# A change to a kernel

A Trainium2 kernel in Tile. Each change is traced through the code before it is run; then its result is given, and at the end why.

## The inputs

From the reference program:

~~~python
D_MODEL = 1024
BATCH = 1
SEQ = 2048
DEPTH = 1
DEC_BATCH = 8
DEC_SEQ = 8
PAST_LEN = 16384
PAGE_SIZE = 128
MIX_DIM = 2 * D_MODEL
CONV_WIDTH = 4
SSD_DIM = D_MODEL
SSD_HEADDIM = 64
SSD_HEADS = SSD_DIM // SSD_HEADDIM
SSD_GROUPS = 4
SSD_HPG = SSD_HEADS // SSD_GROUPS
SSD_STATE = 128
SSD_CONV_DIM = SSD_DIM + 2 * SSD_GROUPS * SSD_STATE
SSD_CHUNK = 128
LRU_DIM = D_MODEL // 2
LRU_BLOCKS = 8
LRU_BLOCK_DIM = LRU_DIM // LRU_BLOCKS
LRU_C = 8.0
S5_DIM = D_MODEL // 2
S5_GROUP = 16
S5_NGROUPS = S5_DIM // S5_GROUP
S5_STATE = 64
EPS = 1e-6
OFF_XBC = SSD_DIM
OFF_DT = OFF_XBC + SSD_CONV_DIM
OFF_LRU = OFF_DT + SSD_HEADS
OFF_LRU_G = OFF_LRU + LRU_DIM
OFF_S5 = OFF_LRU_G + LRU_DIM
OFF_S5_G = OFF_S5 + S5_DIM
IN_DIM = OFF_S5_G + S5_DIM
SPLITS = (OFF_XBC, OFF_DT, OFF_LRU, OFF_LRU_G, OFF_S5, OFF_S5_G)
kernel_name = "hymba_ssd_rglru_s5_step"
_first_inputs = setup_inputs
_narrow_inputs = setup_inputs
~~~

The reference program's inputs, by name, type and shape:

~~~text
x_prompt: float32 [1, 2048, 1024]
x_sample: float32 [8, 8, 1024]
state_ssd: float32 [1, 8, 16, 64, 128]
state_ssd_conv: float32 [1, 8, 3, 2048]
state_lru: float32 [1, 8, 512]
state_lru_conv: float32 [1, 8, 3, 512]
state_s5_re: float32 [1, 8, 32, 64]
state_s5_im: float32 [1, 8, 32, 64]
norm_g: float32 [1, 1024]
w_in: float32 [1, 1024, 5136]
ssd_conv_w: float32 [1, 4, 2048]
ssd_conv_b: float32 [1, 2048]
ssd_dt_bias: float32 [1, 16]
ssd_a_log: float32 [1, 16]
ssd_d: float32 [1, 16]
ssd_norm_g: float32 [1, 1024]
lru_conv_w: float32 [1, 4, 512]
lru_conv_b: float32 [1, 512]
lru_wa: float32 [1, 8, 64, 64]
lru_ba: float32 [1, 512]
lru_wx: float32 [1, 8, 64, 64]
lru_bx: float32 [1, 512]
lru_lambda: float32 [1, 512]
s5_lambda_re: float32 [1, 32, 64]
s5_lambda_im: float32 [1, 32, 64]
s5_log_dt: float32 [1, 32]
s5_b_re: float32 [1, 32, 64, 16]
s5_b_im: float32 [1, 32, 64, 16]
s5_c_re: float32 [1, 32, 16, 64]
s5_c_im: float32 [1, 32, 16, 64]
s5_d: float32 [1, 512]
s5_glu_w: float32 [1, 512, 512]
s5_glu_b: float32 [1, 512]
w_out: float32 [1, 2048, 1024]
final_norm_g: float32 [1024]
~~~

## The kernel

This version passes the check below. Parts that the changes do not touch are left out, as marked.

~~~python
from contextlib import ExitStack, contextmanager
import concourse.bass as bass
import concourse.tile as tile
from concourse import mybir
from concourse._compat import with_exitstack
from concourse.masks import make_identity
F32 = mybir.dt.float32
F16 = mybir.dt.float16
BF16 = mybir.dt.bfloat16
I32 = mybir.dt.int32
AF = mybir.ActivationFunctionType
ALU = mybir.AluOpType
AX = mybir.AxisListType.X
PSUM = bass.MemoryType.PSUM
DRAM = bass.MemoryType.DRAM
SEQ, DB, DS = 2048, 8, 8
NS = DB * DS
T = SEQ + NS
D = 1024
KD = 8
EPS = 1e-6
SG = 512
SEGS = [(0, SG), (SG, SG), (2 * SG, SG), (3 * SG, SG), (SEQ, NS)]
TT_ = [(i * 128, 128) for i in range(16)] + [(SEQ, NS)]
OFF_DT = 3072
NCH = 16
XSC = 2.0 ** 10
XDT = 1
B_LRU, B_LRUG, B_S5, B_S5G = 24, 28, 32, 36
# ... lines 30 to 39 left out
):
    nc = tc.nc
    V, A, G, P, S = nc.vector, nc.scalar, nc.gpsimd, nc.tensor, nc.sync
    const = ctx.enter_context(tc.tile_pool(name="const", bufs=1))
    dram = ctx.enter_context(tc.tile_pool(name="dram", bufs=1, space=DRAM))
    xpool = ctx.enter_context(tc.tile_pool(name="xs", bufs=8))
    wp = ctx.enter_context(tc.tile_pool(name="wp", bufs=6))
    tmp = ctx.enter_context(tc.tile_pool(name="tmp", bufs=2))
    st = ctx.enter_context(tc.tile_pool(name="st", bufs=2))
    pmm = ctx.enter_context(tc.tile_pool(name="pmm", bufs=3, space=PSUM))
# ... lines 50 to 53 left out
    id32 = const.tile([128, 128], F32, name="id32")
# ... lines 55 to 60 left out
    G.affine_select(out=bmask, in_=ones[:NS, :NS].rearrange("p (b t) -> p b t", b=DB), pattern=[[-DS, DB], [0, DS]],
                    compare_op=ALU.is_ge, fill=0.0, base=0, channel_multiplier=1)
    G.affine_select(out=bmask, in_=bmask, pattern=[[DS, DB], [0, DS]],
                    compare_op=ALU.is_ge, fill=0.0, base=DS - 1, channel_multiplier=-1)
    bmf = bmask.rearrange("p b t -> p (b t)")
# ... lines 66 to 68 left out
    A.activation(out=warm, in_=ones[:, 0:1], func=AF.Sqrt)
    cols = const.tile([128, NCOL], F32, name="cols")
    hcols = const.tile([128, NCOL], F32, name="hcols")
    def col(nm, i, src=cols):
        c = COL[nm] + i
        return src[:, c:c + 1]
    def rsqrt_of(out, v, n, scale=1.0, width=1, keep=lambda i: i):
        bufs = 1 if width > 2 else 2
        r0 = tmp.tile([128, width], F32, name="rs0", tag=f"rs0_{width}", bufs=bufs)
        r1 = tmp.tile([128, width], F32, name="rs1", tag=f"rs1_{width}", bufs=bufs)
        keep(A.activation(out=r0[:n], in_=v, func=AF.Sqrt, bias=eps[:n]))
        def rest():
            keep(V.reciprocal(out=r0[:n], in_=r0[:n]))
            keep(V.tensor_tensor(r1[:n], r0[:n], r0[:n], op=ALU.mult))
            keep(V.scalar_tensor_tensor(r1[:n], v, EPS, r1[:n], op0=ALU.add, op1=ALU.mult))
            keep(V.tensor_scalar(r1[:n], r1[:n], -0.5 * scale, 1.5 * scale, op0=ALU.mult, op1=ALU.add))
            keep(V.tensor_tensor(out, r0[:n], r1[:n], op=ALU.mult))
        return rest
    def pow2_bits(out, src, k):
        V.tensor_scalar(out.bitcast(I32), src.bitcast(I32), -1.0, float(k << 23), op0=ALU.mult, op1=ALU.add)
    def exponent(out, src):
        V.tensor_scalar(out, src, 2.0 ** -100, None, op0=ALU.max)
        V.tensor_scalar(out.bitcast(I32), out.bitcast(I32), 0x7F800000, None, op0=ALU.bitwise_and)
    def root_exponent(out, src):
        V.tensor_scalar(out.bitcast(I32), src.bitcast(I32), 0.5, float(4 << 23), op0=ALU.mult, op1=ALU.max)
        V.tensor_scalar(out.bitcast(I32), out.bitcast(I32), 0x7F800000, None, op0=ALU.bitwise_and)
# ... lines 95 to 99 left out
        V.tensor_scalar(k, r, 1.4426950408889634, None, op0=ALU.mult)
        V.tensor_scalar(k, k, 12582912.0, None, op0=ALU.add)
# ... lines 102 to 108 left out
        V.scalar_tensor_tensor(out, p, 1.0, k, op0=ALU.add, op1=ALU.mult)
# ... lines 110 to 115 left out
        V.tensor_scalar(az, u, 2.0, None, op0=ALU.add)
        V.reciprocal(out=az, in_=az)
        V.tensor_tensor(u, u, az, op=ALU.mult)
        V.tensor_tensor(s2, u, u, op=ALU.mult)
# ... lines 120 to 123 left out
        V.scalar_tensor_tensor(u, u, 2.0, az, op0=ALU.mult, op1=ALU.mult)
        V.scalar_tensor_tensor(out, z, 0.0, u, op0=ALU.max, op1=ALU.add)
# ... lines 126 to 132 left out
    def bcast_scales(sq, k0, k1, k2=None, tag="sc", bufs=10, acc=(pss, "s")):
        m = tmp.tile([128, 1], F32, name="sc_m", tag=tag + "_m")
        out = tmp.tile([128, 4], F32, name="sc_out", tag=tag + "_out", bufs=bufs)
        ps = bank(*acc, "ps_sc")[:, 0:1]
        P.matmul(ps, lhsT=ones, rhs=sq, start=True, stop=True)
# ... lines 138 to 144 left out
        V.tensor_tensor(m, m, m, op=ALU.mult)
        return m
    class Block:
        def __init__(self, c0):
            self.done = None
            self.age = 0
            self.left = False
            self.mx = tmp.tile([128, 1], F32, name="w_mx", tag="w_mx", bufs=4)
            self.r = wp.tile([128, KD, 128], F32, name="w32", tag="w32", bufs=2)
            S.dma_start(out=self.r, in_=w_blk[c0])
            self.w = wp.tile([128, 2, KD, 128], F16, name="whl", tag="whl")
            if len(WB) < NMAX:
                V.tensor_reduce(self.mx, self.r.rearrange("p k c -> p (k c)"), axis=AX, op=ALU.max, apply_absolute_value=True)
                squared(self.mx)
            else:
                A.activation(out=self.w[:, 1].bitcast(BF16), in_=self.r, func=AF.Square, accum_out=self.mx)
            if len(WB) < 6:
                self.finish((pss, "s"))
        def finish(self, acc=(pmm, "mm")):
            if self.done is None:
                w = self.w
                su = bcast_scales(self.mx, 204, 244, 243, acc=acc)
                A.activation(out=w[:, 0], in_=self.r, func=AF.Copy, scale=su[:, 0:1])
                V.scalar_tensor_tensor(w[:, 1], self.r, su[:, 0:1], w[:, 0], op0=ALU.mult, op1=ALU.subtract)
                self.done = w, su[:, 1:2], su[:, 2:3]
            return self.done
# ... lines 171 to 185 left out
        for c0 in W_ORDER[len(WB):len(WB) + n]:
# ... lines 187 to 197 left out
        ps = bank(pmm, "mm", "ps_mm")
# ... lines 199 to 203 left out
    def seg_tile(tag, name, s, pool, w=SG, bufs=None, wsmp=NS):
        if s == 4:
            return pool.tile([128, wsmp], F32, name=name + "s", tag=tag + "s", bufs=2 if pool is st else 1)
        return pool.tile([128, w], F32, name=name, tag=tag, bufs=bufs)
    xsm = const.tile([128, 2, KD, NS], F16, name="xsm")
    XH[4], XL[4] = xsm[:, 0], xsm[:, 1]
    XT = {}
    def x_load(s, xp, os=None):
        s0, sn = SEGS[s]
# ... lines 213 to 223 left out
    def x_first(xp):
# ... lines 225 to 228 left out
        def sq(i):
            ss = tmp.tile([128, 1], F32, name="ss2", tag="ss2", bufs=4)
            rs = tmp.tile([128, 1], F32, name="rs2", tag="rs2", bufs=4)
            hl = xp.tile([128, 2, D], F16, name="xhl", tag="xhl", bufs=4)
# ... lines 233 to 238 left out
        def rstd(i):
# ... lines 240 to 243 left out
        def low(i):
            xt, hl, rs = tl[i][:3]
# ... lines 246 to 278 left out
    def x_split(s, xp):
        s0, sn = SEGS[s]
# ... lines 281 to 284 left out
        for o2 in range(0, sn, 256):
            os = [o for o in (o2, o2 + 128) if o < sn]
            m = len(os)
            ss = tmp.tile([128, 2], F32, name="ss2", tag="ss2", bufs=4)
            rs = tmp.tile([128, 2], F32, name="rs2", tag="rs2", bufs=4)
            hls = [xp.tile([128, 2, D], F16, name="xhl", tag="xhl", bufs=4) for _ in os]
            for i, o in enumerate(os):
                xt = XT[s0 + o]
                sq = st.tile([128, D], BF16, name="xsq", tag="yhl", bufs=3)
# ... lines 294 to 296 left out
            for i, o in enumerate(os):
                xt, hl, r = XT[s0 + o], hls[i], rs[:n, i:i + 1]
# ... lines 299 to 309 left out
    class Tail:
        def __init__(self, b):
            self.halo = None
            self.t27 = tails[:, b, :].rearrange("p (a b) -> p a b", b=3)
# ... lines 314 to 325 left out
        A.activation(out=raw[:, 3:SG + 3], in_=ps, func=AF.Copy, scale=un)
# ... lines 327 to 329 left out
    def conv(out, raw, s, w, b):
# ... lines 331 to 334 left out
        else:
            o = out
            tap = [raw[:, j:j + SG] for j in range(4)]
        A.activation(out=o, in_=tap[0], func=AF.Identity, scale=w[0], bias=b)
        for j in range(1, 4):
            V.scalar_tensor_tensor(o, tap[j], w[j], o, op0=ALU.mult, op1=ALU.add)
    def gate(ps, un2, s):
        n = SEGS[s][1]
        th = seg_tile("th", "th", s, st)
        pz = seg_tile("pz", "pz", s, st)
# ... lines 345 to 388 stand in the diff
    SSD_ORD = [(0,), (1,), (2, 4), (3,)]
    dt_all = const.tile([128, 17, 16], F32, name="dt_all")
    nacum = const.tile([128, 17, 16], F32, name="nacum")
    te = const.tile([128, 17, 16], F32, name="te")
    dec = const.tile([128, 16, 16], F32, name="dec")
    decs = const.tile([128, 8, 16], F32, name="decs")
    hd = const.tile([128, 3, 16], F32, name="hd")
# ... lines 396 to 401 stand in the diff
        dtb, nega, dd16 = (hd[:, i, :] for i in range(3))
        exp_acc(nega, nega, [128, 16], tmp, "ex16")
        V.tensor_scalar(nega, nega, -1.0, None, op0=ALU.mult)
        d2 = dd16.rearrange("p (j e) -> p j e", e=2)
        V.tensor_copy(dpair[0:64], d2[0:64, :, 0])
        V.tensor_copy(dpair[64:128], d2[64:128, :, 1])
        w = dp.tile([128, KD, 16], F32, name="wdt")
        S.dma_start(out=w, in_=w_dt)
        mx = tmp.tile([128, 4], F32, name="w_mx", tag="w_mx4")
# ... lines 411 to 413 left out
        A.activation(out=w16[:, :, 0:16], in_=w, func=AF.Copy, scale=su[:, 0:1])
# ... lines 415 to 417 left out
        un = dp.tile([128, 1], F32, name="dtun")
        V.tensor_copy(un, su[:, 1:2])
        DT.update(dtb=dtb, nega=nega, w16=w16, d32=d32, un=un)
    def dt_seg(s):
        w16, d32 = DT["w16"], DT["d32"]
        s0, sn = SEGS[s]
# ... lines 424 to 435 left out
    def dt_finish(dp):
        dtb, nega, d32, un = (DT[x] for x in ("dtb", "nega", "d32", "un"))
        z = dp.tile([128, 17, 16], F32, name="dtz")
        V.tensor_tensor(z, d32[:, :, 0:16], d32[:, :, 16:32], op=ALU.add)
        V.scalar_tensor_tensor(z, z, un, dtb.unsqueeze(1).to_broadcast([128, 17, 16]), op0=ALU.mult, op1=ALU.add)
        softplus(dt_all, z, [128, 17, 16], dp, "spd")
        V.tensor_tensor(z, dt_all, nega.unsqueeze(1).to_broadcast([128, 17, 16]), op=ALU.mult)
        return z
    def dt_sums(dp, dta):
        tri = dp.tile([128, 128], F32, name="tri")
# ... lines 446 to 452 stand in the diff
        flat = dta[:, 0:16, :].rearrange("p c h -> p (c h)")
        ps = bank(pss, "g", "ps_dt")
        P.matmul(ps[:, 0:256], lhsT=tri, rhs=flat, start=True, stop=True)
        P.matmul(ps[:, 256:512], lhsT=stri, rhs=flat, start=True, stop=True)
        V.tensor_scalar(nacum[:, 0:16, :].rearrange("p c h -> p (c h)"), ps[:, 0:256], -1.0, None, op0=ALU.mult)
        A.activation(out=te[:, 0:16, :].rearrange("p c h -> p (c h)"), in_=ps[:, 256:512], func=AF.Exp)
        ps = bank(pss, "y", "ps_dt")
        P.matmul(ps[:, 0:256], lhsT=ones, rhs=flat, start=True, stop=True)
        A.activation(out=dec.rearrange("p c h -> p (c h)"), in_=ps[:, 0:256], func=AF.Exp)
        dtm = dp.tile([NS, 8, 16], F32, name="dtm", tag="spdu", bufs=1)
        V.tensor_tensor(dtm, dta[:NS, 16, :].unsqueeze(1).to_broadcast([NS, 8, 16]),
                        bmask[:, :, 0].unsqueeze(2).to_broadcast([NS, 8, 16]), op=ALU.mult)
        ps = bank(pss, "s", "ps_dt")
        P.matmul(ps[:NS, 0:16], lhsT=tri_s, rhs=dta[:NS, 16, :], start=True, stop=True)
        P.matmul(ps[:NS, 16:32], lhsT=stri_s, rhs=dta[:NS, 16, :], start=True, stop=True)
        V.tensor_scalar(nacum[:NS, 16, :], ps[:NS, 0:16], -1.0, None, op0=ALU.mult)
        A.activation(out=te[:NS, 16, :], in_=ps[:NS, 16:32], func=AF.Exp)
        ps = bank(pss, "g", "ps_dt")
        P.matmul(ps[:, 0:128], lhsT=ones[:NS, :], rhs=dtm.rearrange("p b h -> p (b h)"), start=True, stop=True)
        A.activation(out=decs.rearrange("p b h -> p (b h)"), in_=ps[:, 0:128], func=AF.Exp)
    def dt_rows(sc):
        at = sc.tile([128, 2, 128], F32, name="at", tag="yg5", bufs=2)
        ps = bank(ptp, "tp", "ps_tp")
        for a in range(2):
            P.transpose(ps[:, a * 128:(a + 1) * 128], nacum[:, 8 * a:8 * a + 8, :].rearrange("p c h -> p (c h)"), id32)
# ... lines 478 to 506 stand in the diff
        tp = bank(ptp, "tp", "ps_tp")
        for j in range(2):
            P.transpose(tp[:n, j * 128:(j + 1) * 128], xs[j][:, q0:q0 + n], id32)
        P.transpose(tp[:n, 256:384], BT[:, q0:q0 + n], id32)
        xdt = sp.tile([128, 4, 64], F32, name="xdt", tag="xdt")
        xw = sp.tile([128, 4, 64], F32, name="xw", tag="xw")
        bs = sp.tile([128, 128], F32, name="bs", tag="bs")
        V.tensor_tensor(xdt[:n], tp[:n, 0:256].rearrange("p (h e) -> p h e", h=4),
                        dt_all[:n, c, 4 * g:4 * g + 4].unsqueeze(2).to_broadcast([n, 4, 64]), op=ALU.mult)
        A.copy(bs[:n], tp[:n, 256:384])
        G.tensor_tensor(xw[:n], xdt[:n], te[:n, c, 4 * g:4 * g + 4].unsqueeze(2).to_broadcast([n, 4, 64]), op=ALU.mult)
        return xdt, xw, bs
    def ssd_chunk(sp, g, xs, BT, CT, c, H):
        q0 = (c * 128) % SG
        bcq = sp.tile([128, 4, 128], F32, name="bcq", tag="bcq")
        S.dma_start(out=bcq, in_=aT[c, 4 * g:4 * g + 4, :].unsqueeze(0).to_broadcast([128, 4, 128]))
        xdt, xw, bs = transposed(sp, xs, BT, q0, 128, g, c)
# ... lines 524 to 530 stand in the diff
                P.matmul(o[h], lhsT=xdt[:, h, :], rhs=m[:, h, :], start=True, stop=(c == 0))
            if c:
                for h in (2 * j, 2 * j + 1):
                    P.matmul(o[h], lhsT=H[:, h, :], rhs=ce[:, h, :], start=False, stop=True)
        ps = bank(pss, "s", "ps_s")
        P.matmul(ps[:, 0:256], lhsT=bs, rhs=xw.rearrange("p h e -> p (h e)"), start=True, stop=True)
        hn = sp.tile([128, 4, 64], F32, name="hst", tag="hst")
# ... lines 538 to 547 left out
    def ssd_sample(sp, g, xs, BT, CT):
        n = NS
        bcq = sp.tile([128, 4, 128], F32, name="bcq", tag="bcq")
        S.dma_start(out=bcq[:, :, :n], in_=aTs[4 * g:4 * g + 4, :].unsqueeze(0).to_broadcast([128, 4, n]))
        hbs = []
        for q in range(2):
            hb = sp.tile([128, 4, 4, 64], F32, name="hb", tag="hb", bufs=2)
            S.dma_start(out=hb, in_=ssd_st[g, :, 4 * q:4 * q + 4])
# ... lines 556 to 562 stand in the diff
                h = 2 * j + e
                P.matmul(yp[64 * e:64 * e + 64, 0:n], lhsT=xdt[:n, h, :], rhs=m[:n, h, :n], start=True, stop=False)
            for b in range(8):
                for e in range(2):
                    h = 2 * j + e
                    P.matmul(yp[64 * e:64 * e + 64, 8 * b:8 * b + 8], lhsT=hbs[b // 4][:, b % 4, h, :],
                             rhs=ce[:, h, 8 * b:8 * b + 8], start=False, stop=(b == 7))
            V.scalar_tensor_tensor(xs[j], xs[j], dpair[:, 2 * g + j:2 * g + j + 1], yp[:, 0:n], op0=ALU.mult, op1=ALU.add)
        for q in range(2):
            hb = hbs[q]
            bm = sp.tile([NS, 4, 128], F32, name="bm", tag="bm", bufs=1)
            G.tensor_tensor(bm, bs[:n].unsqueeze(1).to_broadcast([n, 4, 128]),
                            bmask[:, 4 * q:4 * q + 4, 0].unsqueeze(2).to_broadcast([n, 4, 128]), op=ALU.mult)
            G.tensor_tensor(hb, hb, decs[:, 4 * q:4 * q + 4, 4 * g:4 * g + 4].unsqueeze(3).to_broadcast([128, 4, 4, 64]), op=ALU.mult)
            for i in range(2):
                ps = bank(pss, "s", "ps_s")
                for b in range(2):
                    P.matmul(ps[:, 256 * b:256 * b + 256], lhsT=bm[:, 2 * i + b, :], rhs=xw[:n].rearrange("p h e -> p (h e)"),
                             start=True, stop=True)
# ... lines 582 to 596 stand in the diff
            w, un, _ = ws[i]
            b = blks[i]
            raw = conv_raw(in_proj(w, s), un, s, tls[i], stS[:, b, :])
            if s == 3:
                w_ahead()
            x = seg_tile("xxbc"[i] + str(i % 2), "x", s, sx if i < 2 else sp, SG, 5 if i < 2 else 2)
            conv(x, raw, s, [col("sconv_w", 16 * j + b, hcols) for j in range(4)], col("sconv_b", b, hcols))
            th = seg_tile("th", "th", s, st)
            A.activation(out=th, in_=x, func=AF.Tanh)
            V.scalar_tensor_tensor(x, th, 1.0, x, op0=ALU.add, op1=ALU.mult)
            return x
        def gated(j, s, y):
# ... lines 609 to 624 stand in the diff
            for i in range(4):
                for s in segs:
                    xb[s].append(channels(i, s))
            for s in segs:
                x0, x1, BT, CT = xb[s]
                if s == 4:
                    ssd_sample(sp, g, (x0, x1), BT, CT)
                else:
                    for c in range(4 * s, 4 * s + 4):
                        H = ssd_chunk(sp, g, (x0, x1), BT, CT, c, H)
            if 3 in segs:
                S.dma_start(out=o_ssd_p[g], in_=H)
                done()
# ... lines 638 to 646 stand in the diff
        nl = lp.tile([128, 4], F32, name="nl")
        c = COL["lru_lam"]
        V.tensor_scalar(nl, cols[:, c:c + 4], -1.0, None, op0=ALU.mult)
        softplus(cf, nl, [128, 4], lp, "spl")
# ... lines 651 to 659 left out
    def emit_lru(lp, blocks):
        for b in blocks:
            bd = BD[b]
            wx, wg = WB[B_LRU + b], WB[B_LRUG + b]
            row = Row(8 + b, wg)
# ... lines 665 to 669 left out
            for grp in LRU_ORD:
                L = []
                for s in grp:
# ... lines 673 to 698 left out
                    sq = A.activation(out=vw(a2), in_=av, func=AF.Square)
# ... lines 700 to 706 left out
                for s, t, ti, xr, a, vw in L:
# ... lines 708 to 719 left out
                    else:
                        G.tensor_tensor(ti, ti, t, op=ALU.mult)
                        hs = ti
                        V.tensor_tensor_scan(hs, a, ti, hs_prev[:, SG - 1:SG] if s else 0.0, op0=ALU.mult, op1=ALU.add)
                        hv = hs
                        if s == 3:
                            G.tensor_copy(t9[:, b, 0:1], hs[:, SG - 1:SG])
                    pz = gate(in_proj(wg[0], s), wg[2], s)
                    if s == 3:
# ... lines 729 to 743 stand in the diff
        nch = n // 8
        u = xp.tile([128, 8, 64], F32, name="u5", tag="u5", bufs=2)
        A.activation(out=u[:, :, :nch].rearrange("p j c -> p c j"), in_=in_proj(w[0], s).rearrange("p (c j) -> p c j", j=8),
                     func=AF.Copy, scale=w[1])
        S.dma_start(out=ub[b, :, :, s0 // 8:s0 // 8 + nch], in_=u[:, :, :nch])
    def renorm(w):
        t = tmp.tile([128, 2, 16], F32, name="rn_t", tag="rn_t")
        V.tensor_tensor(t, w, w, op=ALU.mult)
# ... lines 752 to 755 left out
    def s5_consts(sc):
        def s16(name, k=1):
            return sc.tile([128, k, 16] if k > 1 else [128, 16], F32, name=name)
        def scr(name, shape):
            return sc.tile(list(shape), F32, name=name, tag="scr", bufs=2)
# ... lines 761 to 772 left out
        dl, mag, th, kk, t1, t2 = (s16(f"s5_{i}") for i in range(6))
        exp_acc(dl, L[:, 2], [128, 16], tmp, "ex16")
        V.tensor_tensor(mag, lre, dl, op=ALU.mult)
        exp_acc(mag, mag, [128, 16], tmp, "ex16")
        V.tensor_tensor(th, lim, dl, op=ALU.mult)
        V.tensor_scalar(kk, th, 0.15915494309189535, None, op0=ALU.mult)
        V.tensor_scalar(kk, kk, 12582912.0, None, op0=ALU.add)
# ... lines 780 to 787 left out
        A.activation(out=uw[:, 0], in_=t1, func=AF.Sin)
        A.activation(out=uw[:, 1], in_=th, func=AF.Sin)
# ... lines 790 to 808 left out
        V.tensor_tensor(dn, lre, lre, op=ALU.mult)
        V.tensor_tensor(t2, lim, lim, op=ALU.mult)
        V.tensor_tensor(dn, dn, t2, op=ALU.add)
        V.reciprocal(out=dn, in_=dn)
        V.tensor_tensor(t4[0], t1, lre, op=ALU.mult)
        V.tensor_tensor(t4[1], ai, lim, op=ALU.mult)
        V.tensor_tensor(t4[2], ai, lre, op=ALU.mult)
        V.tensor_tensor(t4[3], t1, lim, op=ALU.mult)
# ... lines 817 to 838 left out
    TRS = []
    def s5_tables(sc, b):
# ... lines 841 to 873 left out
        if b < 2:
            TRS.append(sc.tile([128, 8, 8, 16], F32, name="TR5", tag=f"TR5{b}"))
# ... lines 876 to 883 left out
        ps = bank(ptp, "tp", "ps_tp")
# ... lines 885 to 892 left out
        S.dma_start(out=dm.rearrange("h g o -> h (g o)"),
                    in_=s5_d[128 * b:128 * b + 128].unsqueeze(0).to_broadcast([16, 128]))
        G.affine_select(out=dm, in_=dm, pattern=[[0, 8], [1, 16]], compare_op=ALU.is_equal, fill=0.0, base=0, channel_multiplier=-1)
# ... lines 896 to 921 left out
    def s5_load(sc):
        if UQ:
            b, j = UQ.pop(0)
            u2 = sc.tile([128, 2, 264], F32, name="u25", tag="u25", bufs=4)
# ... lines 926 to 929 left out
    def s5_core(sc, b, tabs, gates):
        W, CA, sl, TR = tabs
        h0, vl, sS, mag = (K5[x] for x in ("h0", "vl", "sS", "mag"))
        for j in range(4):
            pj = 4 * b + j
            u2 = U5.pop(0)
# ... lines 936 to 970 left out
                yg = sc.tile([128, 264], F32, name="yg5", tag="yg5", bufs=2)
# ... lines 972 to 981 left out
    def s5_last(sc):
# ... lines 983 to 986 left out
        a8 = [Ap[:, q, :, 8:9].to_broadcast([128, 16, 8]) for q in range(2)]
        cmul(V, fin[:, 0, :, 1:9], fin[:, 1, :, 1:9], h0[:, 0], h0[:, 1], a8[0], a8[1], [tF[:, i] for i in range(4)])
        V.tensor_tensor(fin[:, :, :, 1:9], fin[:, :, :, 1:9], sS, op=ALU.add)
        S.dma_start(out=o_s5, in_=fin)
    ZGATES = [(c0, s) for s in ORD for c0 in ZG[:2]] + [(c0, s) for c0 in ZG[2:] for s in ORD]
    def zgates(n):
        for _ in range(n):
            c0, s = ZGATES.pop(0)
# ... lines 995 to 1010 stand in the diff
        mx = tmp.tile([128, 4], F32, name="w_mx", tag="g_mx")
        V.tensor_reduce(mx[:, 0:1], ysq, axis=AX, op=ALU.max)
        su = bcast_scales(mx[:, 0:1], 204, 254, None, "gl", 3, (ptp, "tp"))
        ys = []
        for b in range(4):
            y = gp.tile([128, 2, 8, 264], F16, name="y5", tag="y5", bufs=4)
# ... lines 1017 to 1019 left out
                r = gp.tile([128, 512], F32, name="y32", tag="y5s", bufs=2)[:, :n]
# ... lines 1021 to 1025 left out
    def glu_gw(gp, mb, yun):
        mx = tmp.tile([128, 4], F32, name="w_mx", tag="g_mx")
        r = st.tile([128, 4, 128], F32, name="gw32", tag="raw", bufs=3)
        S.dma_start(out=r, in_=glu_w[mb])
        w = gp.tile([128, 2, 4, 128], F16, name="gw5", tag="gw5", bufs=1)
        A.activation(out=w[:, 1].bitcast(BF16), in_=r, func=AF.Square, accum_out=mx[:, 0:1])
        su = bcast_scales(mx[:, 0:1], 204, 253, None, "gl", 3, (ptp, "tp"))
        un = tmp.tile([128, 1], F32, name="gw_un", tag="gw_un", bufs=4)
        V.tensor_tensor(un, su[:, 1:2], yun, op=ALU.mult)
        A.activation(out=w[:, 0], in_=r, func=AF.Copy, scale=su[:, 0:1])
        V.scalar_tensor_tensor(w[:, 1], r, su[:, 0:1], w[:, 0], op0=ALU.mult, op1=ALU.subtract)
        return w, un
    def emit_glu(gp, lp, ys, mbs):
# ... lines 1039 to 1045 stand in the diff
                y = gp.tile([128, 8, 64], F32, name="y5s", tag="y5s", bufs=2)[:, :, :nch]
                S.dma_start(out=y, in_=yb[mb, :, :, c0:c0 + nch])
                ps = bank(ptp, "tp", "ps_mm")
                for k in range(4):
                    h, l = (ys[k][:, q, :, c0:c0 + nch] for q in range(2))
# ... lines 1051 to 1053 left out
                th = seg_tile("th", "th", s, st)
                A.activation(out=th, in_=ps[:, :n], func=AF.Tanh, scale=un, bias=col("glu_b", mb, hcols))
                g = seg_tile("lg", "g5", s, lp, bufs=5)
                S.dma_start(out=g, in_=pzb[mb, :, s0:s0 + n])
                V.scalar_tensor_tensor(th.rearrange("p (i c) -> p i c", i=8), th.rearrange("p (i c) -> p i c", i=8), 1.0,
# ... lines 1059 to 1066 stand in the diff
        for k in range(k0, k0 + nk):
            if (k - k0) % 2 == 0:
                wo = xpool.tile([128, 2, 2, D], F16, name="wo", tag="xs")
            tiles.append(wo[:, (k - k0) % 2])
            w = wp.tile([128, D], F32, name="wo32", tag="w32", bufs=2)
            S.dma_start(out=w, in_=w_out[k * 128:(k + 1) * 128, :])
            m = tmp.tile([128, 1], F32, name="o_m", tag="o_m")
            r = tmp.tile([128, 1], F32, name="o_r", tag="o_r", bufs=4)
            ng = col("ssd_norm_g", k) if k < 8 else 1.0
            A.activation(out=tiles[-1][:, 1, :].bitcast(BF16), in_=w, func=AF.Square, scale=ng, accum_out=m)
            root_exponent(m, m)
            pow2_bits(r, m, 204)
            pow2_bits(rb[:, k - k0:k - k0 + 1], r, 254)
            if k < 8:
                V.tensor_scalar(r, r, ng, None, op0=ALU.mult)
            A.activation(out=tiles[-1][:, 0, :], in_=w, func=AF.Copy, scale=r)
            V.scalar_tensor_tensor(tiles[-1][:, 1, :], w, r, tiles[-1][:, 0, :], op0=ALU.mult, op1=ALU.subtract)
        return tiles, rb
    def w_out_scale(tiles, rb, k0):
        nk = len(tiles)
        V.tensor_tensor(rb[:, :nk], rb[:, :nk], rinv[:, k0:k0 + nk], op=ALU.mult)
        m1 = tmp.tile([128, 4], F32, name="w_mx", tag="w_mx4")
        V.tensor_reduce(m1[:, 0:1], rb[:, :nk], axis=AX, op=ALU.max)
        su = bcast_scales(squared(m1[:, 0:1]), 190, 254)
        V.tensor_scalar(rb[:, :nk], rb[:, :nk], su[:, 0:1], None, op0=ALU.mult)
        for k, w in enumerate(tiles):
            V.tensor_scalar(w, w, rb[:, k:k + 1], None, op0=ALU.mult)
        return su[:, 1:2]
    def out_half(tiles, yt, n, o, ps, c):
        nk = len(tiles)
        for k, w in enumerate(tiles):
            h, l = yt[k][0][:, o:o + n], yt[k][1][:, o:o + n]
# ... lines 1099 to 1111 stand in the diff
            ps = bank(pmm, "mm", "ps_o")[:n]
            out_half(tiles, yt, n, o, ps, c)
            V.scalar_tensor_tensor(res[:n, c], ps, un, res[:n, c], op0=ALU.mult, op1=ALU.add)
    def out_sample(tiles, yt, un, res):
        ps = bank(pmm, "mm", "ps_o")
        nk = len(tiles)
        for k, w in enumerate(tiles):
            h, l = (yt[k][q][:, :NS] for q in range(2))
            for i, (y, q) in enumerate(((h, 0), (h, 1), (l, 0))):
                for hf in range(2):
                    P.matmul(ps[64 * hf:64 * hf + NS], lhsT=y, rhs=w[:, q, 512 * hf:512 * hf + 512],
                             start=(k == 0 and i == 0), stop=(k == nk - 1 and i == 2))
        V.scalar_tensor_tensor(res, ps, un, res, op0=ALU.mult, op1=ALU.add)
    def out_res(t0, n):
        res = wp.tile([128, D], F32, name="res", tag="whl")
        S.dma_start(out=res[:n], in_=x[t0:t0 + n])
        return res
# ... lines 1129 to 1132 left out
    def pool(stack, name, side, bufs=1):
        return stack.enter_context(tc.tile_pool(name=name, bufs=bufs, side=side, reuse_waits="tile"))
# ... lines 1135 to 1137 left out
    dp = pool(p0, "dtp", "right")
    x_load(0, xp, [0])
    gbc = xp.tile([128, D], F32, name="gbc", tag="gbc", bufs=1)
    S.dma_start(out=gbc, in_=norm_g.unsqueeze(0).to_broadcast([128, D]))
    x_load(0, xp, [128, 256, 384])
    S.dma_start(out=cols, in_=chan)
    first = x_first(xp)
    V.tensor_scalar(hcols, cols, 0.5, None, op0=ALU.mult)
# ... lines 1146 to 1179 left out
    sc = pool(s5, "s5c", "right")
# ... lines 1181 to 1194 left out
    gp = pool(ga, "glu", "left")
# ... lines 1196 to 1203 left out
    sA, sB = ExitStack(), ExitStack()
    sx = pool(sA, "ssx", "left")
    sp = pool(sB, "ssw", "right", 2)
    for g in range(4):
# ... lines 1208 to 1215 stand in the diff
    for i, (t0, n) in enumerate(TT_):
        s = min(t0 // SG, 4)
        o = t0 - SEGS[s][0]
        P.matmul(ps[:n, i:i + 1], lhsT=sqacc[s][:, o:o + n], rhs=ones[:, 0:1], start=True, stop=True)
    P.matmul(ps[NS:, 16:17], lhsT=sqacc[4], rhs=ones[:, 0:1], start=True, stop=True)
    V.tensor_scalar(ss17, ps[:, 0:17], 1.0 / D, None, op0=ALU.mult)
    rsqrt_of(rstd, ss17, 128, 1.0, 17)()
    S.dma_start(out=o_conv, in_=tails)
    S.dma_start(out=o_lru, in_=t9)
    sA.close()
    ob = pool(oq, "outb", "left")
# ... lines 1227 to 1248 stand in the diff
    pair = ob.tile([128, 2, NS], F32, name="pair")
# ... lines 1250 to 1288 stand in the diff
    A.activation(out=yo, in_=res, func=AF.Square, scale=D ** -0.5, accum_out=ss)
    ps = bank(pss, "g", "ps_q")[:, 0:1]
    P.matmul(ps, lhsT=pair.rearrange("p f t -> p (f t)"), rhs=ss, start=True, stop=True)
    rsqrt_of(rs, ps, 128)()
    V.scalar_tensor_tensor(yo, res, rs, fgs, op0=ALU.mult, op1=ALU.mult)
    for hf in range(2):
        S.dma_start(out=o_y[SEQ:SEQ + NS, 512 * hf:512 * hf + 512], in_=yo[64 * hf:64 * hf + 64])
    oq.close()
def lay_out(i):
# ... lines 1298 to 1305 left out
    bs = [i[n][0].reshape(16, 128, 16).transpose(1, 0, 2).reshape(128, 256) for n in ("s5_b_re", "s5_b_im")]
    cs = [i[n][0].reshape(16, 2, 16, 64).transpose(1, 3, 0, 2).reshape(128, 256) for n in ("s5_c_re", "s5_c_im")]
    hs = [i[n][0].reshape(8, 16, 128).transpose(2, 1, 0).reshape(128, 128) for n in ("state_s5_re", "state_s5_im")]
    rows = lambda a: a.reshape(24, -1, 128).transpose(2, 1, 0).reshape(128, -1)
    st = cat([rows(i["state_ssd_conv"][0]), rows(i["state_lru_conv"][0]),
# ... lines 1311 to 1342 left out
def kernel(**inputs):
# ... lines 1344 to 1350 left out
    for name, a in lay_out({k: _np.asarray(v) for k, v in inputs.items()}).items():
        arrays[f"in_{name}_dram"] = a
        args.append(nc.dram_tensor(f"in_{name}_dram", a.shape, _mybir.dt.from_np(a.dtype), kind="ExternalInput").ap())
    for i, shape in enumerate(OUTS):
        args.append(nc.dram_tensor(f"out_{i}_dram", shape, _mybir.dt.float32, kind="ExternalOutput").ap())
# ... lines 1356 to 1359 left out
~~~

## The check

Each version is built for the chip and then run in the instruction-level simulator with its race detector on. The run must end, and the outputs must be finite and agree with the reference within bounds. A version can fail by a data race, a semaphore race, a deadlock, NaN or inf, wrong values, a read of memory that it has not written, or a refusal by the build. The simulator fills memory that was never written with NaN and refuses most reads of bytes that still belong to an earlier tile. Tile gives a tile its slot at its first write; tiles of one tag take their slots in the order in which the code first writes them, while other ready work may be reordered; a deadlock over slots is found when the kernel is built.

## Change 1, to the kernel above

~~~diff
--- before.py
+++ after.py
@@ -345,44 +345,30 @@
         A.activation(out=th, in_=ps, func=AF.Tanh, scale=un2)
         V.scalar_tensor_tensor(pz, th, 1.0, ps, op0=ALU.add, op1=ALU.mult)
         return pz
-    ysp = dram.tile([16, 128, 2, T], F16, name="ysp")
+    ysp = dram.tile([16, 128, T], F32, name="ysp")
     rinv = const.tile([128, 16], F32, name="rinv")
+    rsc = const.tile([128, 16], F32, name="rsc")
     class Row:
-        def __init__(self, kt, un2, c=1.0):
-            self.kt, self.w, self.c = kt, un2, c
+        def __init__(self, kt, un):
+            self.kt, self.un = kt, un
             self.mx = tmp.tile([128, 5], F32, name="y_mx", tag="y_mx", bufs=6)
-            self.seg = {}
-        @property
-        def un2(self):
-            return self.w[2] if isinstance(self.w, Block) else self.w
-        def add(self, s, g):
-            self.seg[s] = g
-            V.tensor_reduce(self.mx[:, s:s + 1], g, axis=AX, op=ALU.max, apply_absolute_value=True)
-        def squares(self, s, g, out):
-            self.seg[s] = g
-            A.activation(out=out, in_=g, func=AF.Square, accum_out=self.mx[:, s:s + 1])
-        def finish(self, sums=False, keep=None):
+            self.left = 5
+        def add(self, s, g, out):
+            un = self.un[2] if isinstance(self.un, Block) else self.un
+            n = SEGS[s][1]
+            S.dma_start(out=ysp[self.kt, :, SEGS[s][0]:SEGS[s][0] + n], in_=g)
+            A.activation(out=out[:, :n], in_=g, func=AF.Square, scale=un, accum_out=self.mx[:, s:s + 1])
+            self.left -= 1
+            if not self.left:
+                self.finish(un)
+        def finish(self, un):
             m = tmp.tile([128, 1], F32, name="y_m", tag="y_m")
-            r = tmp.tile([128, 1], F32, name="y_r", tag="y_r", bufs=3)
-            V.tensor_reduce(m, self.mx, axis=AX, op=ALU.add if sums else ALU.max)
-            ri = rinv[:, self.kt:self.kt + 1]
-            if sums:
-                root_exponent(m, m)
-                pow2_bits(r, m, 204)
-                pow2_bits(ri, r, 254)
-            else:
-                exponent(m, m)
-                pow2_bits(r, m, 268)
-                pow2_bits(ri, r, 254)
-                V.tensor_scalar(ri, ri, self.un2, self.c, op0=ALU.mult, op1=ALU.mult)
-            for s in range(5):
-                s0, n = SEGS[s]
-                g = self.seg[s]
-                hl = keep[:, :, s0:s0 + n] if keep else st.tile([128, 2, SG], F16, name="yhl", tag="yhl", bufs=3)[:, :, :n]
-                A.activation(out=hl[:, 0], in_=g, func=AF.Copy, scale=r)
-                V.scalar_tensor_tensor(hl[:, 1], g, r, hl[:, 0], op0=ALU.mult, op1=ALU.subtract)
-                if not keep:
-                    S.dma_start(out=ysp[self.kt, :, :, s0:s0 + n], in_=hl)
+            r, ri = rsc[:, self.kt:self.kt + 1], rinv[:, self.kt:self.kt + 1]
+            V.tensor_reduce(m, self.mx, axis=AX, op=ALU.add)
+            root_exponent(m, m)
+            pow2_bits(r, m, 204)
+            pow2_bits(ri, r, 254)
+            V.tensor_scalar(r, r, un, None, op0=ALU.mult)
     ORD = [0, 4, 1, 2, 3]
     LRU_ORD = [(0, 4, 1), (2, 3)]
     MIX = [([0], []), ([1], [0, 1]), ([2], [2, 3])]
@@ -396,6 +382,9 @@
     dpair = const.tile([128, 8], F32, name="dpair")
     aT = dram.tile([NCH, 16, 128], F32, name="aT")
     aTs = dram.tile([16, NS], F32, name="aTs")
+    eT = dram.tile([NCH, 16, 128], F32, name="eT")
+    eTs = dram.tile([16, NS], F32, name="eTs")
+    tri_s = const.tile([NS, NS], F32, name="tri_s")
     DT = {}
     def dt_w(dp):
         S.dma_start(out=hd, in_=heads.unsqueeze(0).to_broadcast([128, 3, 16]))
@@ -446,7 +435,6 @@
         G.affine_select(out=tri, in_=ones, pattern=[[1, 128]], compare_op=ALU.is_ge, fill=0.0, base=0, channel_multiplier=-1)
         stri = dp.tile([128, 128], F32, name="stri")
         G.affine_select(out=stri, in_=ones, pattern=[[-1, 128]], compare_op=ALU.is_gt, fill=0.0, base=0, channel_multiplier=1)
-        tri_s = dp.tile([NS, NS], F32, name="tri_s")
         G.tensor_tensor(tri_s, tri[:NS, :NS], bmf, op=ALU.mult)
         stri_s = dp.tile([NS, NS], F32, name="stri_s")
         G.tensor_tensor(stri_s, stri[:NS, :NS], bmf, op=ALU.mult)
@@ -478,29 +466,33 @@
         P.transpose(ps[:16, 256:320], nacum[:NS, 16, :], id32[:NS, :NS])
         V.tensor_scalar(at.rearrange("p a q -> p (a q)"), ps[:, 0:256], -1.0, None, op0=ALU.mult)
         S.dma_start(out=aT.rearrange("(a c) h q -> (c h) a q", a=2), in_=at)
+        et = sc.tile([128, 2, 128], F32, name="et", tag="yg5", bufs=2)
+        A.activation(out=et.rearrange("p a q -> p (a q)"), in_=ps[:, 0:256], func=AF.Exp, scale=-1.0)
+        S.dma_start(out=eT.rearrange("(a c) h q -> (c h) a q", a=2), in_=et)
         ats = sc.tile([16, NS], F32, name="ats", tag="yg5", bufs=2)
         V.tensor_scalar(ats, ps[:16, 256:320], -1.0, None, op0=ALU.mult)
         S.dma_start(out=aTs, in_=ats)
+        ets = sc.tile([16, NS], F32, name="ets", tag="yg5", bufs=2)
+        A.activation(out=ets, in_=ps[:16, 256:320], func=AF.Exp, scale=-1.0)
+        S.dma_start(out=eTs, in_=ets)
     sqacc = {}
     def scores(sp, g, BT, CT, q0, n, bcq, c):
         gp = bank(pss, "g", "ps_g")
         P.matmul(gp[:n, :n], lhsT=BT[:, q0:q0 + n], rhs=CT[:, q0:q0 + n], start=True, stop=True)
         e = sp.tile([128, 4, 128], F32, name="e", tag="e")
-        G.tensor_tensor(e[:n, :, :n], bcq[:n, :, :n], nacum[:n, c, 4 * g:4 * g + 4].unsqueeze(2).to_broadcast([n, 4, n]),
-                        op=ALU.add)
-        G.affine_select(out=e[:n, :, :n], in_=e[:n, :, :n], pattern=[[0, 4], [1, n]], compare_op=ALU.is_ge, fill=-200.0,
-                        base=0, channel_multiplier=-1)
-        A.activation(out=e[:n, :, :n], in_=e[:n, :, :n], func=AF.Exp)
-        gb = gp[:n, :n]
+        gm = sp.tile([128, 128], F32, name="gm", tag="gm")[:n, :n]
+        for h in range(4):
+            A.activation(out=e[:n, h, :n], in_=bcq[:n, h, :n], func=AF.Exp, bias=nacum[:n, c, 4 * g + h:4 * g + h + 1])
         if c == 16:
-            gm = sp.tile([128, 128], F32, name="gm", tag="bs")
-            gb = gm[:n, :n]
-            V.tensor_tensor(gb, gp[:n, :n], bmf, op=ALU.mult)
-        V.tensor_tensor(e[:n, :, :n], e[:n, :, :n], gb.unsqueeze(1).to_broadcast([n, 4, n]), op=ALU.mult)
+            V.tensor_tensor(gm, gp[:n, :n], tri_s, op=ALU.mult)
+        else:
+            A.copy(gm, gp[:n, :n])
+            G.affine_select(out=gm, in_=gm, pattern=[[1, n]], compare_op=ALU.is_ge, fill=0.0, base=0, channel_multiplier=-1)
+        V.scalar_tensor_tensor(e[:n, :, :n], e[:n, :, :n], 1.0, gm.unsqueeze(1).to_broadcast([n, 4, n]), op0=ALU.min, op1=ALU.mult)
         return e
-    def c_decayed(sp, CT, q0, n, bcq):
+    def c_decayed(sp, CT, q0, n, src):
         ce = sp.tile([128, 4, 128], F32, name="ce", tag="ce")
-        A.activation(out=ce[:, :, :n], in_=bcq[:, :, :n], func=AF.Exp)
+        S.dma_start(out=ce[:, :, :n], in_=src.unsqueeze(0).to_broadcast([128, 4, n]))
         G.tensor_tensor(ce[:, :, :n], ce[:, :, :n], CT[:, q0:q0 + n].unsqueeze(1).to_broadcast([128, 4, n]), op=ALU.mult)
         return ce
     def transposed(sp, xs, BT, q0, n, g, c):
@@ -524,7 +516,7 @@
         m = scores(sp, g, BT, CT, q0, 128, bcq, c)
         yp = bank(pss, "y", "ps_y")
         if c:
-            ce = c_decayed(sp, CT, q0, 128, bcq)
+            ce = c_decayed(sp, CT, q0, 128, eT[c, 4 * g:4 * g + 4, :])
         o = [yp[64 * (h % 2):64 * (h % 2) + 64, (h // 2) * 128:(h // 2) * 128 + 128] for h in range(4)]
         for j in range(2):
             for h in (2 * j, 2 * j + 1):
@@ -556,7 +548,7 @@
             hbs.append(hb)
         xdt, xw, bs = transposed(sp, xs, BT, 0, n, g, 16)
         m = scores(sp, g, BT, CT, 0, n, bcq, 16)
-        ce = c_decayed(sp, CT, 0, n, bcq)
+        ce = c_decayed(sp, CT, 0, n, eTs[4 * g:4 * g + 4, :])
         for j in range(2):
             yp = bank(pss, "y", "ps_y")
             for e in range(2):
@@ -582,15 +574,10 @@
                 hv = hb[:, 2 * i:2 * i + 2].rearrange("p b h e -> p (b h e)")
                 V.tensor_tensor(hv, hv, ps, op=ALU.add)
             S.dma_start(out=o_ssd_s[g, :, 4 * q:4 * q + 4], in_=hb)
-    SSD_ROWS = []
-    def ssd_rows(keep=(None, None)):
-        for k in keep:
-            if SSD_ROWS:
-                SSD_ROWS.pop(0).finish(True, k)
     def ssd_group(sx, sp, g, done):
         blks = [2 * g, 2 * g + 1, 8 + g, 12 + g]
         ws = [WB[c0] for c0 in SB(g)]
-        rows = [Row(2 * g + j, None) for j in range(2)]
+        rows = [Row(2 * g + j, unz[:, 2 * g + j:2 * g + j + 1]) for j in range(2)]
         tls = [Tail(b) for b in blks]
         H = None
         def channels(i, s):
@@ -609,16 +596,13 @@
             s0, n = SEGS[s]
             pz = seg_tile("pz", "pz", s, st)
             S.dma_start(out=pz, in_=zb[2 * g + j, :, s0:s0 + n])
-            th = seg_tile("th", "th", s, st)
-            A.activation(out=th, in_=pz, func=AF.Tanh)
-            V.scalar_tensor_tensor(pz, th, 1.0, pz, op0=ALU.add, op1=ALU.mult)
             V.tensor_tensor(y, y, pz, op=ALU.mult)
             if g == 0 and j == 0:
                 sqacc[s] = sx.tile([128, SEGS[s][1]], F32, name="sqacc", tag=f"sqacc{s}", bufs=1)
-                rows[j].squares(s, y, sqacc[s])
+                rows[j].add(s, y, sqacc[s])
             else:
                 sq = seg_tile("th", "sq", s, st)
-                rows[j].squares(s, y, sq)
+                rows[j].add(s, y, sq)
                 G.tensor_tensor(sqacc[s], sqacc[s], sq, op=ALU.add)
         for segs in SSD_ORD:
             xb = {s: [] for s in segs}
@@ -638,9 +622,6 @@
             for j in range(2):
                 for s in segs:
                     gated(j, s, xb[s][j])
-            if 0 in segs:
-                ssd_rows()
-        SSD_ROWS.extend(rows)
     t9 = const.tile([128, 4, 9], F32, name="t9")
     cf = const.tile([128, 4], F32, name="cf")
     def lru_const(lp):
@@ -729,15 +710,15 @@
                         w_ahead()
                     g = seg_tile("lg", "lg", s, lp, bufs=5)
                     V.tensor_tensor(vw(g), vw(pz), hv, op=ALU.mult)
-                    row.add(s, g)
+                    row.add(s, g, pz)
                     if s == 4:
                         hs = hs_prev
-            row.finish()
     ub = dram.tile([4, 128, 8, 264], F32, name="ub")
     yb = dram.tile([4, 128, 8, 264], F32, name="yb")
     pzb = dram.tile([4, 128, T], F32, name="pzb")
     zb = dram.tile([8, 128, T], F32, name="zb")
     un5 = const.tile([128, 4], F32, name="un5")
+    unz = const.tile([128, 8], F32, name="unz")
     ysq = const.tile([128, 32], F32, name="ysq")
     def s5_u(w, b, s, xp):
         s0, n = SEGS[s]
@@ -995,16 +976,11 @@
             w, _, un2 = WB[c0]
             s0, n = SEGS[s]
             ps = in_proj(w, s)
-            if c0 < 8:
-                pz = seg_tile("pz", "pz", s, st)
-                A.activation(out=pz, in_=ps, func=AF.Copy, scale=un2)
-                S.dma_start(out=zb[c0, :, s0:s0 + n], in_=pz)
-            else:
-                b = c0 - B_S5G
-                if s == 0:
-                    V.tensor_copy(un5[:, b:b + 1], un2)
-                pz = gate(ps, un2, s)
-                S.dma_start(out=pzb[b, :, s0:s0 + n], in_=pz)
+            un, dst = (unz[:, c0:c0 + 1], zb[c0]) if c0 < 8 else (un5[:, c0 - B_S5G:c0 - B_S5G + 1], pzb[c0 - B_S5G])
+            if s == 0:
+                V.tensor_scalar(un, un2, 1.0 if c0 < 8 else 0.5, None, op0=ALU.mult)
+            pz = gate(ps, un2, s)
+            S.dma_start(out=dst[:, s0:s0 + n], in_=pz)
             if s == 3:
                 w_ahead()
     def glu_load(gp):
@@ -1039,7 +1015,7 @@
         ys, yun = ys
         for mb in mbs:
             gw, un = glu_gw(gp, mb, yun)
-            row = Row(12 + mb, un5[:, mb:mb + 1], 0.5)
+            row = Row(12 + mb, un5[:, mb:mb + 1])
             for s in range(5):
                 s0, n = SEGS[s]
                 c0, nch = s0 // 8, n // 8
@@ -1059,8 +1035,7 @@
                                        y, op0=ALU.add, op1=ALU.mult)
                 V.tensor_tensor(g.rearrange("p (c i) -> p c i", i=8), g.rearrange("p (c i) -> p c i", i=8),
                                 th.rearrange("p (i c) -> p c i", i=8), op=ALU.mult)
-                row.add(s, g)
-            row.finish()
+                row.add(s, g, th)
     def w_out_rows(k0, nk):
         tiles = []
         rb = tmp.tile([128, 8], F32, name="rb", tag="rb", bufs=3)
@@ -1099,13 +1074,15 @@
             P.matmul(ps, lhsT=h, rhs=w[:, 0, c], start=(k == 0), stop=False)
             P.matmul(ps, lhsT=h, rhs=w[:, 1, c], start=False, stop=False)
             P.matmul(ps, lhsT=l, rhs=w[:, 0, c], start=False, stop=(k == nk - 1))
-    def load_yt(k0, k1, t0, n, pool, tag, bufs=None):
-        out = []
-        for q in range(2):
-            t = pool.tile([128, k1 - k0, SG if tag == "yt1" else 256], F16, name="yt", tag=tag, bufs=bufs)
-            S.dma_start(out=t[:, :, :n], in_=ysp[k0:k1, :, q, t0:t0 + n].rearrange("k p t -> p k t"))
-            out.append(t)
-        return [(out[0][:, k, :], out[1][:, k, :]) for k in range(k1 - k0)]
+    def load_yt(k0, t0, n):
+        r = oa.tile([128, 8, 256], F32, name="y32", tag="y32", bufs=2)
+        S.dma_start(out=r[:, :, :n], in_=ysp[k0:k0 + 8, :, t0:t0 + n].rearrange("k p t -> p k t"))
+        hl = (oa if k0 else ob).tile([128, 8, 2, 256], F16, name="yt", tag=f"yt{k0}", bufs=2)
+        for k in range(8):
+            c = rsc[:, k0 + k:k0 + k + 1]
+            A.activation(out=hl[:, k, 0, :n], in_=r[:, k, :n], func=AF.Copy, scale=c)
+            V.scalar_tensor_tensor(hl[:, k, 1, :n], r[:, k, :n], c, hl[:, k, 0, :n], op0=ALU.mult, op1=ALU.subtract)
+        return [(hl[:, k, 0, :], hl[:, k, 1, :]) for k in range(8)]
     def out_part(tiles, yt, un, n, o, res):
         for hf in range(2):
             c = slice(512 * hf, 512 * hf + 512)
@@ -1208,8 +1185,6 @@
         ssd_group(sx, sp, g, sB.close if g == 3 else (lambda: None))
     oq = ExitStack()
     oa = pool(oq, "outa", "right")
-    ylast = [oa.tile([128, 2, T], F16, name="ylast", tag=f"ylast{j}") for j in range(2)]
-    ssd_rows(ylast)
     rstd = const.tile([128, 17], F32, name="rstd")
     ss17 = const.tile([128, 17], F32, name="ss17")
     ps = bank(pss, "g", "ps_g")
@@ -1227,22 +1202,16 @@
     NPRE = 6
     w1, rb1 = w_out_rows(8, 8)
     u1 = w_out_scale(w1, rb1, 8)
-    w0, rb0 = w_out_rows(0, 6)
+    w0, rb0 = w_out_rows(0, 8)
+    pre = []
+    for i in range(NPRE):
+        if i % 2 == 0:
+            yt1 = load_yt(8, 128 * i, 256)
+        pre.append(out_res(128 * i, 128))
+        out_part(w1, yt1, u1, 128, 128 * (i % 2), pre[i])
     u0 = w_out_scale(w0, rb0, 0)
-    w2, rb2 = w_out_rows(6, 2)
-    pre = []
-    yt0 = load_yt(0, 6, 0, 256, oa, "yt0", 4)
-    for i in range(NPRE):
-        if i == 4:
-            yt1 = load_yt(8, 16, SG, SG, ob, "yt1", 4)
-        elif i % 2 == 0:
-            yt1 = load_yt(8, 16, 128 * i, 256, wp, "whl")
-        pre.append(out_res(128 * i, 128))
-        out_part(w1, yt1, u1, 128, 128 * (i % 2) if i < 4 else 128 * (i - 4), pre[i])
-    u2 = w_out_scale(w2, rb2, 6)
-    rsu = tmp.tile([128, 2, 17], F32, name="rsu", tag="rsu", bufs=1)
-    V.tensor_scalar(rsu[:, 0], rstd, u0, None, op0=ALU.mult)
-    V.tensor_scalar(rsu[:, 1], rstd, u2, None, op0=ALU.mult)
+    rsu = tmp.tile([128, 17], F32, name="rsu", tag="rsu", bufs=1)
+    V.tensor_scalar(rsu, rstd, u0, None, op0=ALU.mult)
     fg = ob.tile([128, D], F32, name="fg")
     S.dma_start(out=fg, in_=final_g.unsqueeze(0).to_broadcast([128, D]))
     fgs = ob.tile([128, 512], F32, name="fgs")
@@ -1250,39 +1219,33 @@
     for hf in range(2):
         S.dma_start(out=fgs[64 * hf:64 * hf + 64], in_=final_g[512 * hf:512 * hf + 512].unsqueeze(0).to_broadcast([64, 512]))
         G.tensor_tensor(pair[:, hf], id32[:, 0:NS], id32[:, NS:], op=ALU.add)
-    for s in range(4):
-        s0, sn = SEGS[s]
-        if s > 1:
-            yt1 = load_yt(8, 16, s0, sn, ob, "yt1", 4)
-        for t0 in range(s0, s0 + sn, 128):
-            n = 128
-            i, o = t0 // 128, t0 - s0
-            if i % 2 == 0 and i:
-                yt0 = load_yt(0, 6, t0, 256, oa, "yt0", 4)
-            yt2 = [(y[:, 0, t0:], y[:, 1, t0:]) for y in ylast]
-            if i < NPRE:
-                res = pre[i]
-            else:
-                res = out_res(t0, n)
-                out_part(w1, yt1, u1[:n], n, o, res)
-            out_part(w0, yt0, rsu[:n, 0, i:i + 1], n, o % 256, res)
-            out_part(w2, yt2, rsu[:n, 1, i:i + 1], n, 0, res)
-            ss = tmp.tile([128, 1], F32, name="ss", tag="ss", bufs=4)
-            rs = tmp.tile([128, 1], F32, name="rs", tag="rs", bufs=4)
-            yo = wp.tile([128, D], F32, name="yo", tag="w32", bufs=2)
-            A.activation(out=yo[:n], in_=res[:n], func=AF.Square, scale=D ** -0.5, accum_out=ss[:n])
-            rsqrt_of(rs[:n], ss[:n], n)()
-            V.scalar_tensor_tensor(yo[:n], res[:n], rs[:n], fg[:n], op0=ALU.mult, op1=ALU.mult)
-            S.dma_start(out=o_y[t0:t0 + n], in_=yo[:n])
-    yt1 = load_yt(8, 16, SEQ, NS, ob, "yt1", 4)
-    yt0 = load_yt(0, 6, SEQ, NS, oa, "yt0", 4)
-    yt2 = [(y[:, 0, SEQ:], y[:, 1, SEQ:]) for y in ylast]
+    n = 128
+    for i in range(16):
+        t0, o = 128 * i, 128 * (i % 2)
+        if i % 2 == 0:
+            yt0 = load_yt(0, t0, 256)
+            if i >= NPRE:
+                yt1 = load_yt(8, t0, 256)
+        if i < NPRE:
+            res = pre[i]
+        else:
+            res = out_res(t0, n)
+            out_part(w1, yt1, u1, n, o, res)
+        out_part(w0, yt0, rsu[:, i:i + 1], n, o, res)
+        ss = tmp.tile([128, 1], F32, name="ss", tag="ss", bufs=4)
+        rs = tmp.tile([128, 1], F32, name="rs", tag="rs", bufs=4)
+        yo = wp.tile([128, D], F32, name="yo", tag="w32", bufs=2)
+        A.activation(out=yo[:n], in_=res[:n], func=AF.Square, scale=D ** -0.5, accum_out=ss[:n])
+        rsqrt_of(rs[:n], ss[:n], n)()
+        V.scalar_tensor_tensor(yo[:n], res[:n], rs[:n], fg[:n], op0=ALU.mult, op1=ALU.mult)
+        S.dma_start(out=o_y[t0:t0 + n], in_=yo[:n])
+    yt1 = load_yt(8, SEQ, NS)
+    yt0 = load_yt(0, SEQ, NS)
     res = wp.tile([128, 512], F32, name="ress", tag="whl")
     for hf in range(2):
         S.dma_start(out=res[64 * hf:64 * hf + 64], in_=x[SEQ:SEQ + NS, 512 * hf:512 * hf + 512])
     out_sample(w1, yt1, u1, res)
-    out_sample(w0, yt0, rsu[:, 0, 16:17], res)
-    out_sample(w2, yt2, rsu[:, 1, 16:17], res)
+    out_sample(w0, yt0, rsu[:, 16:17], res)
     ss = tmp.tile([128, 1], F32, name="ss", tag="ss", bufs=4)
     rs = tmp.tile([128, 1], F32, name="rs", tag="rs", bufs=4)
     yo = wp.tile([128, 512], F32, name="yos", tag="w32", bufs=2)
~~~

### Trace

1. Hunks in order.
- `Row`: `ysp` becomes F32 `[16,128,T]`; new const `rsc`; `add` stores `g`, squares it with `scale=un` into `out`, accumulates into `mx` (tag `y_mx`, bufs 6); the fifth `add` calls `finish`.
- New DRAM `eT`, `eTs`; `tri_s` moves from `dp` to `const`.
- `dt_rows`: `et`, `ets` (tag `yg5`, bufs 2) take `Exp` of the `tp` bank and are stored.
- `scores`: four `Exp` activations with bias replace add, mask, `Exp`; new tag `gm`; final `min` with 1.0, then `mult`.
- `c_decayed`: `ce` comes by DMA from `eT`/`eTs`.
- `ssd_rows` removed; SSD rows get `unz`; `gated` loses its tanh.
- LRU and GLU call `row.add(s, g, pz)` and `row.add(s, g, th)`.
- `zgates`: all blocks go through `gate`; `unz`, `un5` written at `s == 0`.
- `load_yt`: tags `y32` (`oa`), `yt8` (`oa`), `yt0` (`ob`); hi/lo split at load.
- Output: `ylast`, `w2` removed; `w_out_rows(0, 8)`; `rsu` is `[128,17]`.

2. `scores`, the exponent. Before, the line `G.affine_select(... fill=-200.0 ...)` stood between the add and `AF.Exp`. Now `A.activation(out=e[:n, h, :n], in_=bcq[:n, h, :n], func=AF.Exp, bias=nacum[...])` runs on all 128×128 positions. `tri` keeps column q ≥ partition p, so `nacum[q]` is minus the inclusive cumulative sum of `dta`. `dta` is `dt_all` (a softplus, positive) times `nega` (−exp, negative), so `nacum` rises along the chunk. `aT` holds `-nacum`. The argument at (p, q) is `nacum[p] - nacum[q]`. For q ≥ p it is ≤ 0. For q < p it is positive: at p = 1, q = 0 one step of dt·|a|; at p = 64, q = 0 sixty-four steps; at p = 127, q = 0 it is 127 steps.

3. Does that argument overflow? fp32 exp leaves the finite range at about 88.7. At p = 127, q = 0 this needs a mean dt·|a| of 88.7/127 ≈ 0.70 per token in one of 16 heads and one of 16 chunks, 256 head-chunk pairs. The drawn values of `heads` are not printed. dt is the softplus of a projection of the normalised input plus a bias; softplus(0) is 0.69 and the projection adds an upward tail. `|a|` is an exponential of a per-head parameter. With |a| of a few units in any head, a mean dt of 0.1 to 0.2 is enough. The Trainium skill, page "ScalarE: Activation LUTs", mentions clamping of out-of-range inputs and says exp overflows far positive; which finite input gives inf it does not state. So `e` most likely holds +inf below the diagonal after this activation.

4. Does the next line remove it? `V.scalar_tensor_tensor(e, e, 1.0, gm..., op0=ALU.min, op1=ALU.mult)` gives min(inf, 1.0) = 1.0, times `gm` = 0 below the diagonal, so 0. On and above the diagonal exp ≤ 1 and `min` is idle. The value that reaches `P.matmul(... rhs=m[:, h, :])` is finite and right. The inf, though, is written to SBUF by ScalarE and read as an input by VectorE, so it exists on the way. For c = 16 the sums run within blocks of 8 tokens, so the argument is at most 8 steps and is far less likely to overflow.

5. The mask `gm`. For c < 16, `A.copy(gm, gp[:n, :n])` moves PSUM to SBUF, and `G.affine_select` works on SBUF only, keeping q − p ≥ 0: the same triangle as before. For c = 16, `tri_s` is `tri[:NS,:NS] * bmf`, written in `dt_sums` and now alive in `const`; VectorE takes one PSUM input. All operands are legal.

6. `et`, `ets`. `Exp` with `scale=-1.0` of `nacum` transposed equals exp(`aT`), the old `Exp` of `bcq`; the argument is ≤ 0. Tag `yg5` holds two slots: `at` slot 0, `et` slot 1, `ats` waits on the `aT` store, `ets` on the `eT` store. Neither store waits on a later tile, so no cycle forms. `eT` is a pool tile, written as `aT` is, in the same function, before `ssd_chunk` reads either.

7. Scales. Old `zb` held `ps*un2`, and `gated` formed (tanh+1)·`ps`·`un2`. New `gate` gives (tanh(`ps`·`un2`)+1)·`ps`, lacking `un2`; `unz = un2 * 1.0` restores it in `Square(scale=un)`, so `sqacc` is unchanged. In `finish`, `r` comes from scaled squares, `ri` is its inverse, then `r *= un`; raw `ysp` times `rsc` times `rinv` is `un·g`. GLU: the old `un2 * 0.5` is now folded into `un5`. LRU: old factor `w[2] * 1.0`, new `un = self.un[2]`. The three agree. `ZGATES` puts `s = 0` first through `ORD`; whether all z gates precede `ssd_group` sits in lines left out, but `gated` already reads `zb` from the same calls.

8. Scratch outputs. `row.add(s, g, pz)` follows the read `V.tensor_tensor(vw(g), vw(pz), hv, ...)`, and `th` is read before its `add`; Tile orders the overwrite. `seg_tile` gives widths 512 and 64, matching `out[:, :n]`. Each row sees five segments: `SSD_ORD` 0,1,2,4,3; `LRU_ORD` 0,4,1,2,3; GLU `range(5)`. All five `mx` columns are written before `finish`.

9. Output slots. Tag `xs` has 8 slots: old 4+3+1, new 4+4. `rb` has 8 columns. Tag `whl` has 6 slots and `pre` takes 6; `res` of i = 6 waits for `pre[0]`, freed at i = 0 of the main loop, which needs `yt0` and `u0` among others, all earlier in the code. `yt8` with two slots: loads at i = 0, 2, 4, the third waiting on the matmuls of i = 0, 1, which come earlier in the code. `y32` is freed by the split of its own call. In the main loop i = 6 loads `yt0` then `yt1` at t0 = 768; i = 14 covers 1792–2047; the sample reads `[:NS]` only, as written. No wait points forward.

10. Space. `oa`: old 2×8448 + 4×3072 = 29184 B; new 2×8192 + 2×8192 = 32768 B. `ob`: old 4×8192, new 2×8192. `sp` gains 2×512 B; `const` gains a few hundred bytes. `oa` opens after `sB` closes and grows by 3584 B while `sx` is still open; the total cannot be formed from the printed lines.

11. `load_yt` operands: contiguous runs of 256 fp32 (64 for the sample), same dtype on both DMA sides, `rsc` columns 0–15 all written by `finish` before the output phase.

12. Weighing. Slots, scales, first writes and engine rules close. A refusal for space stays a small possibility. The open fault is the unmasked `Exp` in `scores`: it is independent of schedule, met in the first SSD group whose head decays quickly, and rests on input magnitudes not printed. The `min` repairs the final value, so a pass follows if the transient inf is tolerated or never arises. The check counts inf on the way, so the forecast is a stop on inf in `e`.

Verdict before the run: it produces NaN or inf (chance of passing: 40 in 100).

### Result

The version produced NaN or inf.

~~~text
NonfiniteError: dt.float32@bcq_8200_set+256:[[512, 128], [1, 128]]_acted has 394 nonfinite elements, 2.40478515625%
~~~

## Trying a fix

Steps 2 to 4 found this: `bcq_8200_set+256` is the head `h` = 2 input of the unmasked `Exp` in `scores`; 394 of its 128×128 results (2.40 %) overflow. Capping the biased argument at 0 before `Exp` leaves every kept position unchanged; the later `min` comes too late.

~~~diff
--- before.py
+++ after.py
@@ -483,5 +483,6 @@
         gm = sp.tile([128, 128], F32, name="gm", tag="gm")[:n, :n]
         for h in range(4):
-            A.activation(out=e[:n, h, :n], in_=bcq[:n, h, :n], func=AF.Exp, bias=nacum[:n, c, 4 * g + h:4 * g + h + 1])
+            V.tensor_scalar(e[:n, h, :n], bcq[:n, h, :n], nacum[:n, c, 4 * g + h:4 * g + h + 1], 0.0, op0=ALU.add, op1=ALU.min)
+            A.activation(out=e[:n, h, :n], in_=e[:n, h, :n], func=AF.Exp)
         if c == 16:
             V.tensor_tensor(gm, gp[:n, :n], tri_s, op=ALU.mult)
~~~

With the argument at most 0, `Exp` stays finite and `gm` still zeroes q < p. The kept arguments are the same fp32 sums as in the passing kernel. No tile or byte is added, and the failing version already built, so space and slots should hold. The stop may have hidden a fault in the new row scales or the output phase, but steps 7 to 9 close those, so a pass is likely. Chance of passing: 86 in 100.

The patched version passed the check.

The pass confirms that the cap at 0 ends the overflow and the check finds no second fault behind it; the patched version was not run on a chip. The patch cures the fault and adds no wait beyond its own data. It gives up the bias fused into `Exp`: four VectorE instructions per `scores` call form the sums. The later `op0=ALU.min` with 1.0 has nothing left to cap beyond rounding in `Exp` and could likely be dropped. The same line serves the `c == 16` call.

## Why change 1 failed

The deciding rule is the check's own: the outputs being finite is not enough, because the simulator refuses a non-finite activation result at the instruction that makes it. A later instruction that would remove the value does not count. Before the change the `fill=-200.0` of `G.affine_select` stood in front of `AF.Exp` and kept these entries finite.

By the code, min(inf, 1.0) times a zero of `gm` is 0, so likely only the checker objects; the failing version was not run on a chip.

The trace in hindsight. Steps 2 and 4 decided it, and both hold: the argument is positive below the diagonal, and the cap at 1.0 acts on a value that already exists. Step 3 guessed at the `heads` values, which are not printed; the run confirms the overflow. It also settles the doubt of step 12, since the transient inf is not tolerated. The space doubt of step 10, where no total could be formed, is settled because the build went through. Step 7 rested on left-out lines for the order of the z gates; the patched version leaves the z gates, the scales and the slot counts as the change made them, and it passes.

To carry over. When a change moves a causal mask from before an `Exp` to after it, work out the sign and largest size of the argument at the masked positions. The simulator stops on a non-finite activation result even if a later `min` would remove it, so if that argument can overflow, a clamp or a mask has to bound it before the `Exp`.
